# A change to a kernel

A Trainium2 kernel in Tile. Each change is traced through the code before it is run; then its result is given, and at the end why.

## The inputs

From the reference program:

~~~python
D_MODEL = 1024
BATCH = 1
SEQ = 512
DEPTH = 2
NORM_EPS = 1e-6
N_MOD = 6
Q_BLOCK = 128
NEG_INF = -1e30
SSD_HEADS = 16
SSD_HEAD_DIM = 64
SSD_INNER = SSD_HEADS * SSD_HEAD_DIM
SSD_STATE = 128
SSD_GROUPS = 2
SSD_CONV = 4
SSD_CONV_CH = SSD_INNER + 2 * SSD_GROUPS * SSD_STATE
SSD_CHUNK = 128
MLA_HEADS = 8
MLA_Q_RANK = 384
MLA_KV_RANK = 256
MLA_NOPE = 64
MLA_ROPE = 32
MLA_V = 64
ROPE_THETA = 10000.0
GLA_HEADS = 4
GLA_DK = 128
GLA_DV = 256
GLA_GATE_RANK = 16
GLA_GATE_NORM = 16.0
GLA_CHUNK = 64
NSA_HEADS = 8
NSA_GROUPS = 2
NSA_HEAD_DIM = 64
NSA_CMP_BLOCK = 32
NSA_CMP_STRIDE = 16
NSA_CMP_HIDDEN = 256
NSA_SEL_BLOCK = 64
NSA_N_SEL = 16
NSA_WINDOW = 512
NSA_FORCE = 1e4
FFN_HIDDEN = -(-8 * D_MODEL // (3 * 256)) * 256
L0_SIZES = (SSD_INNER, SSD_CONV_CH, SSD_HEADS, MLA_Q_RANK, MLA_KV_RANK, MLA_ROPE)
L0_IN = sum(L0_SIZES)
L0_CAT = SSD_INNER + MLA_HEADS * MLA_V
L1_IN = sum(L1_SIZES)
L1_CAT = GLA_HEADS * GLA_DV + NSA_HEADS * NSA_HEAD_DIM
DEPTH_2 = 1
def setup_inputs(seed=0):
    out = dict(first_inputs(seed))
    for name, value in second_inputs(seed + 1).items():
        if name != "x":
            out[name + "_2"] = value
    for name, value in third_inputs(seed + 2).items():
        if name != "x":
            out[name + "_3"] = value
    return out
def setup_inputs(seed=0):
    import zlib
    import numpy as np
    out = dict(_drawn_inputs(seed))
    spreads = {}
    factors = {'l0_q_a_norm_g': 3.103}
    for name, (base, spread) in spreads.items():
        noise = np.random.default_rng([zlib.crc32(name.encode()), seed]).standard_normal(out[name].shape)
        drawn = base * np.exp(spread * noise) if base else spread * noise
        out[name] = jnp.asarray(drawn.astype(out[name].dtype))
    for name, factor in factors.items():
        out[name] = (out[name] * factor).astype(out[name].dtype)
    return out
~~~

## The kernel

This version passes the check below. Parts that the changes do not touch are left out, as marked.

~~~python
import collections
from contextlib import ExitStack, contextmanager, nullcontext
import numpy as np
import concourse.bass as bass
import concourse.tile as tile
from concourse import mybir
from concourse._compat import with_exitstack
F32 = mybir.dt.float32
F32R = mybir.dt.float32r
I32 = mybir.dt.int32
U32 = mybir.dt.uint32
AF = mybir.ActivationFunctionType
# ... lines 13 to 20 left out
HALVES = (slice(0, T // 2), slice(T // 2, T))
# ... lines 22 to 36 left out
L0_SLOTS = dict(s4=18, xd=2, xdd=1, st=2)
# ... lines 38 to 41 left out
class Core:
    def __init__(self, ctx, tc, a, offs):
# ... lines 44 to 46 left out
        self.cpool, self.wpool, self.tpool, self.hpool = pool("cpool"), pool("wpool"), pool("tpool"), pool("hpool")
# ... lines 48 to 56 left out
        self.mark, self.st, self.pace = None, "a", None
    def load_consts(self, group, queue=None):
        self.consts(group, self.cpool.tile([128, self.a[group].shape[1]], F32, name=group), queue)
        if group == "vec":
            self.vec = self.groups.pop(group)
        else:
            self.ident = self.c("ident")
# ... lines 64 to 68 left out
    def consts(self, group, t=None, queue=None):
        if t is None:
            t = self.s4([128, self.a[group].shape[1]])
# ... lines 72 to 83 left out
    def nm(self, s):
        self.n += 1
        return f"{s}_{self.n}"
    @contextmanager
    def psum(self, **banks):
        with self.tc.tile_pool(name=self.nm("ps"), bufs=1, space=PSUM) as self.xpool:
# ... lines 90 to 97 left out
    def stream(self, st):
        was, self.st = self.st, st
        yield
        self.st = was
    def tmp(self, shape=(128, T), dt=F32):
        return self.spool.tile(list(shape), dt, tag="t" + self.st, name=self.nm("t" + self.st), bufs=self.tmps[self.st])
    def small(self, shape, tag="sm", bufs=8):
        tag += self.st
        return (self.spool if bufs == 1 else self.tpool).tile(list(shape), F32, tag=tag, name=self.nm(tag), bufs=bufs)
    def ps(self, shape=(128, T), st=None):
        st = st or self.st
        st = "a" if st == "d" else st
        return self.xpool.tile(list(shape), F32, tag="p" + st, name=self.nm("p" + st), bufs=self.banks[st])
    def pg(self):
        return self.pp.tile([128, T], F32, tag="pg", name=self.nm("pg"), bufs=2)
    def s4(self, shape=(128, 2, T), dt=F32, tag="s4"):
        return self.spool.tile(list(shape), dt, tag=tag, name=self.nm(tag), bufs=self.nslots[tag] if isinstance(self.nslots, dict) else self.nslots)
    def fa(self, dt=F32, tag="s4"):
        tiles = {}
# ... lines 117 to 123 left out
    def h4(self, i, dt=F32):
        i %= 8
        t = self.hslots[i]
        if t is None or dt != F32R or t.dtype != F32R:
            self.hslots[i] = t = self.hpool.tile([128, 2, T], dt, tag=f"h{i}", name=self.nm("h"), bufs=1)
        return t
    def ha(self, slots, dt=F32):
        tiles = {}
# ... lines 132 to 148 left out
        at = self.tc.cur_priority
# ... lines 150 to 157 left out
        at = self.tc.cur_priority
# ... lines 159 to 164 left out
        at = self.tc.cur_priority
# ... lines 166 to 172 left out
    def wtiles(self, src, blocks):
        nc, n = self.nc, blocks * 128
        raw, hi, lo = (self.wpool.tile([128, 1024], dt, tag=t, name=self.nm(t), bufs=b)[:, :n] for t, dt, b in (("wraw", F32, WB[0]), ("whi", F32R, WB[1]), ("wlo", F32R, WB[1])))
        o = raw
        if len(src.shape) == 4:
            o, src = raw.rearrange("p (m k n) -> p m k n", m=src.shape[0], n=128), src.rearrange("m p k n -> p m k n")
        else:
            o = raw.rearrange("p (k n) -> p k n", k=src.shape[1])
# ... lines 181 to 184 left out
    def wload(self, w, m0, nm, k0, nk):
        out, per = [], max(1, 8 // nk)
        for m in range(0, nm, per):
            n = min(per, nm - m)
# ... lines 189 to 195 left out
        mm(ps, wh, xl, start=False, stop=False)
        self.mm_mark = mm(ps, wl, xh, start=False, stop=last)
        return i
    def gemm(self, w, x, evac, m0=0, nm=None, wide=0, tail=0):
        nm = w.shape[0] - m0 if nm is None else nm
        n = 0
        if wide:
            n = min(3 if getattr(x, "halved", False) else max(4, wide), nm)
            self.gemm_wide(w, x, evac, m0, n)
        for g in range(n, nm - tail, 2):
            self.gemm_group(w, x, evac, m0 + g, min(2, nm - tail - g))
        if tail:
            self.gemm_tail(w, x, evac, m0 + nm - tail, tail)
    def gemm_group(self, w, x, evac, m0, n):
        nk, at = w.shape[2], self.tc.cur_priority
        pss = [self.pg() for _ in range(n)]
# ... lines 212 to 219 left out
    def gemm_tail(self, w, x, evac, m0, n):
        nk = w.shape[2]
        ws = [self.wload(w, m0, n, k0, min(8, nk - k0)) for k0 in range(0, nk, 8)]
        hooks = {HOOK0: f for f in evac.chain}
        for half in HALVES:
            pss = [self.pg() if half.start == 0 or n == 1 else self.ps(st="a") for _ in range(n)]
# ... lines 226 to 238 left out
    def gemm_wide(self, w, x, evac, m0, n):
        nk = w.shape[2]
        pss = [self.pg() if i < 2 else self.ps(st="ab"[i > 3]) for i in range(n)]
        halves = HALVES if getattr(x, "halved", False) else [slice(0, T)]
# ... lines 243 to 267 left out
    def gemm_tok(self, w, x, evac, n0=0, n=None):
        nc = self.nc
        nk, at = w.shape[1], self.tc.cur_priority
        n = w.shape[2] if n is None else n
        pss = [self.pg() if j < 2 else self.ps(st="a") for j in range(4)]
# ... lines 273 to 290 left out
    def split(self, hi, lo, src, scale=None):
# ... lines 292 to 299 left out
    def sq_acc(self, acc, src, first, scale=1.0):
# ... lines 301 to 303 left out
        else:
            s = self.tmp()[:, : src.shape[-1]]
            nc.scalar.activation(s, src, AF.Square, scale=scale)
            nc.vector.tensor_add(acc, acc, s)
    def tok_sums(self, tiles, p=None, first=True, last=True):
# ... lines 309 to 313 left out
    def pow_rstd(self, p, n, eps, pool=False):
        nc = self.nc
        w = p.shape[-1]
# ... lines 317 to 323 left out
        for _ in range(3):
# ... lines 325 to 328 left out
    def rstd_tok(self, tiles, n, eps=EPS, pool=False):
# ... lines 330 to 334 left out
    def bcast_to(self, p, r, j0):
        for j in range(j0, j0 + r.shape[-1]):
            self.nc.tensor.matmul(p[:, j * 128 : j * 128 + 128], r[:, j - j0 : j - j0 + 1].to_broadcast([128, 128]), self.ident, start=True, stop=True)
    def rstd(self, tiles, n, eps=EPS, pool=False):
# ... lines 339 to 348 left out
    def norm_h(self, r, x, gain, shift=None, update=None, h=None, half=slice(0, T)):
# ... lines 350 to 352 left out
        for k in range(KD):
# ... lines 354 to 364 left out
            else:
                self.mark = nc.scalar.activation(hi, t, AF.Identity, bias=shift(k))
                nc.vector.scalar_tensor_tensor(lo, t, shift(k), hi.bitcast(F32), ALU.add, ALU.subtract)
        return h
    def set_rows(self, h):
        if getattr(h, "rtok", None) is not None:
            h.rows = self.spool.tile([128, T], F32, name=self.nm("rows"))
# ... lines 372 to 377 left out
        held = {}
# ... lines 379 to 393 left out
        evac, after = end()
# ... lines 395 to 399 left out
def _cols(w, idx):
    idx = np.asarray(idx)
    assert len(idx) % 128 == 0
    k = w.shape[0] // 128
# ... lines 404 to 407 left out
def _all(w):
    return _cols(w, np.arange(w.shape[1]))
def _tok(w):
    return _f(w.reshape(-1, 128, w.shape[1]).transpose(1, 0, 2))
def _pv(a):
    return a.reshape(-1, 128).T
def _rows(a, at, n=128):
    out = np.zeros((n, a.shape[1] if a.ndim > 1 else 1), a.dtype)
    out[at : at + a.shape[0]] = a.reshape(a.shape[0], -1)
    return out
def _taps(w):
    t, c = w.shape
# ... lines 420 to 431 left out
WEIGHTS = {
    "xT": lambda i: _f(i["x"][0].T.reshape(8, 128, 512).transpose(1, 0, 2)),
    "pos": lambda i: _f(i["positions"]),
# ... lines 435 to 563 left out
CST = {
    "ident": _grid(lambda p, u: p == u, 128),
    "ones": _grid(lambda p, u: p >= 0, 1),
    "rows": _grid(lambda p, u: u // 4 == u % 4, 16),
    "mhalf": _grid(lambda p, u: np.full(p.shape, -0.5), 1),
# ... lines 569 to 606 left out
def _offsets(parts):
    out, at = {}, 0
    for name, a in parts.items():
        out[name] = (at, a.shape[1])
        at += a.shape[1]
# ... lines 612 to 621 left out
class Layer0:
    def l0_rope(self, tab):
        nc = self.nc
        pi = self.tmp(dt=I32)
        nc.scalar.dma_start(pi, self.a["pos"].partition_broadcast(128))
# ... lines 627 to 641 left out
    def conv_evac(self, out, ps, w, taps, bias=None):
        nc = self.nc
        if bias is None:
            nc.scalar.activation(out, ps, AF.Copy, scale=w(taps - 1))
        else:
            nc.scalar.activation(out, ps, AF.Identity, scale=w(taps - 1), bias=bias)
        for s in range(1, taps):
            nc.vector.scalar_tensor_tensor(out[:, s:], ps[:, : T - s], w(taps - 1 - s), out[:, s:], ALU.mult, ALU.add)
    def silu_half(self, out, u):
        nc = self.nc
        t = self.tmp()[:, : u.shape[-1]]
        nc.scalar.activation(t, u, AF.Tanh)
        nc.vector.scalar_tensor_tensor(out, t, 1.0, u, ALU.add, ALU.mult)
    def softplus(self, out, x, shape):
        nc = self.nc
        e = self.tmp(shape)
        nc.scalar.activation(e, x, AF.Abs)
        nc.scalar.activation(e, e, AF.Exp, scale=-1.0)
        nc.scalar.activation(e, e, AF.Ln, bias=1.0)
        nc.vector.scalar_tensor_tensor(out, x, 0.0, e, ALU.max, ALU.add)
    def scan128(self, out, x):
        for t in (slice(c, c + 128) for c in range(0, T, 128)):
            self.nc.vector.tensor_tensor_scan(out[:, t], self.c("rst128")[: x.shape[0]], x[:, t], 0.0, ALU.mult, ALU.add)
    def attn_scores(self, q, k, w, bias, l, m=None):
        nc = self.nc
        s = self.ps()
        nc.tensor.matmul(s[:, :w], q, k, start=True, stop=True)
        p = self.tmp()
        m = self.small([128, 1], tag="m") if m is None else m
        nc.vector.tensor_tensor_reduce(p[:, :w], s[:, :w], bias, -1.0, 3e38, ALU.add, ALU.min, m)
        nc.scalar.activation(p[:, :w], p[:, :w], AF.Exp, bias=m, scale=-1.0, accum_out=l)
        return p
    def attn_pv(self, o, p, w, v, even=True):
        nc = self.nc
        nb = w // 128
        pt = self.ps()
        for b in range(nb):
            nc.tensor.transpose(pt[:, b * 128 : b * 128 + 128], p[:, b * 128 : b * 128 + 128], self.ident)
        st = self.tmp()
        if even:
            nc.scalar.activation(st[:, :w], pt[:, :w], AF.Copy)
        else:
            nc.vector.tensor_copy(st[:, :w], pt[:, :w])
        for b in range(nb):
            nc.tensor.matmul(o, st[:, b * 128 : b * 128 + 128], v(b), start=b == 0, stop=b == nb - 1)
    def pipeline(self, units, steps=1):
        live = []
        for u in [*units, *[None] * steps]:
            live = [g for g in [u, *live] if g is not None and next(g, live) is not live]
        assert not live
# ... lines 692 to 694 left out
    def l0_body(self, h, end):
# ... lines 696 to 706 left out
        def ev_a(m, ps):
# ... lines 708 to 720 left out
            else:
                nc.scalar.activation(dtr, ps[:16], AF.Identity, bias=self.v("l0_dtb")[:16])
# ... lines 723 to 775 left out
        ev, after = end()
# ... lines 777 to 780 left out
    def l0_attention(self, qh, kh, vt):
        nc = self.nc
        po, l = {}, {}
        def unit(i, hd):
            w, blk = 128 * (i + 1), slice(i * 128, i * 128 + 128)
            if hd == 0:
                po[i], l[i] = self.ps(), self.small([128, 8], tag="l")
            p = self.attn_scores(qh(hd)[:, blk], kh(hd)[:, :w], w, self.c("cmask")[:, T - w :], l[i][:, hd : hd + 1])
            yield
            self.attn_pv(po[i][:, hd * 64 : hd * 64 + 64], p, w, lambda b: vt(b)[:, hd * 64 : hd * 64 + 64], hd % 2)
            if hd == 7:
                li, o = l.pop(i), po.pop(i)
                nc.vector.tensor_scalar(li, li, 1e-30, None, ALU.max)
                nc.vector.reciprocal(li, li)
                ot = self.tmp()
                nc.vector.tensor_mul(ot.rearrange("p (h d) -> p h d", d=64), o.rearrange("p (h d) -> p h d", d=64), li.unsqueeze(2).to_broadcast([128, 8, 64]))
                self.attn_out(qh, ot, blk)
        self.pipeline(unit(i, hd) for i in range(4) for hd in range(8))
    def attn_out(self, out, ot, blk):
        nc = self.nc
        p = self.ps()
        for j in range(4):
            nc.tensor.transpose(p[:, j * 128 : j * 128 + 128], ot[:, j * 128 : j * 128 + 128], self.ident)
# ... lines 804 to 806 left out
    def l0_ssd(self, xbc, zs, misc, cs, fill):
# ... lines 808 to 811 left out
        nc.scalar.activation(al, self.v("l0_alog")[:16], AF.Exp)
        nc.vector.tensor_scalar(adt, dt, al, -1.0, ALU.mult, ALU.mult)
        self.scan128(cs, adt)
        pt = self.ps()
        for c in range(4):
            nc.tensor.transpose(pt[:, c * 16 : c * 16 + 16], dt[:, c * 128 : c * 128 + 128], self.ident[:16, :16])
            nc.tensor.transpose(pt[:, 64 + c * 16 : 80 + c * 16], cs[:, c * 128 : c * 128 + 128], self.ident[:16, :16])
        dc = misc[:, 64:192]
        nc.vector.tensor_copy(dc, pt[:, :128])
        dtT, csT = (dc[:, i * 64 : i * 64 + 64].rearrange("p (c h) -> p c h", h=16) for i in range(2))
        pl = self.ps()
        nc.tensor.matmul(pl[:, :64], self.ident[:, 127:128].to_broadcast([128, 128]), dc[:, 64:], start=True, stop=True)
        ecl, dec = misc[:, 192:256], misc[:, 256:320]
        nc.scalar.activation(ecl, pl[:, :64], AF.Exp)
        nc.vector.tensor_sub(dec, pl[:, :64], dc[:, 64:])
        nc.scalar.activation(dec, dec, AF.Exp)
        ecl, dec = (x.rearrange("p (c h) -> p c h", h=16) for x in (ecl, dec))
        h8 = lambda ap: ap.rearrange("p (h d) -> p h d", d=64)
        by4 = lambda ap: ap.rearrange("p (h l) -> p h l", l=128)
        xds, xdds, bgs, sts = {}, {}, {}, {}
        def chunk(c):
            blk = slice(c * 128, c * 128 + 128)
            xd, bg = self.s4([128, 1024], tag="xd"), self.tmp()
            xds[c], bgs[c] = xd, bg
            p = self.ps()
            for g in range(2):
                nc.tensor.matmul(p[:, g * 128 : g * 128 + 128], xbc(8 + g)[:, blk], xbc(10 + g)[:, blk], start=True, stop=True)
                if c < 3:
                    nc.tensor.transpose(p[:, 256 + g * 128 : 384 + g * 128], xbc(8 + g)[:, blk], self.ident)
            nc.vector.tensor_mul(by4(bg[:, :256]), by4(p[:, :256]), self.c("tri").unsqueeze(1).to_broadcast([128, 2, 128]))
            if c < 3:
                nc.scalar.activation(bg[:, 256:], p[:, 256:], AF.Copy)
            for q in range(2):
                p = self.ps()
                for i in range(4):
                    self.pe_mark = nc.tensor.transpose(p[:, i * 128 : i * 128 + 128], xbc(q * 4 + i)[:, blk], self.ident)
                nc.vector.tensor_mul(h8(xd[:, q * 512 : q * 512 + 512]), h8(p), dtT[:, c, q * 8 : q * 8 + 8].unsqueeze(2).to_broadcast([128, 8, 64]))
            if c < 3:
                xdds[c] = self.s4([128, 1024], tag="xdd")
                nc.gpsimd.tensor_tensor(h8(xdds[c]), h8(xd), dec[:, c].unsqueeze(2).to_broadcast([128, 16, 64]), op=ALU.mult)
        def state(c):
            bg, xdd, new = bgs[c], xdds.pop(c), self.s4([128, 1024], tag="st")
            sts[c] = new
            if c:
                nc.gpsimd.tensor_tensor(h8(new), h8(sts[c - 1]), ecl[:, c].unsqueeze(2).to_broadcast([128, 16, 64]), op=ALU.mult)
            for g in range(2):
                gs = slice(g * 512, g * 512 + 512)
                p = self.ps()
                self.pe_mark = nc.tensor.matmul(p, bg[:, 256 + g * 128 : 384 + g * 128], xdd[:, gs], start=True, stop=True)
                if c == 0:
                    nc.scalar.activation(new[:, gs], p, AF.Copy)
                else:
                    nc.vector.tensor_add(new[:, gs], new[:, gs], p)
        def unit(c, b):
            blk, g = slice(c * 128, c * 128 + 128), b // 2
            if b == 0:
                fill(c)
                if c < 3:
                    state(c)
            if b == 2 and c < 3:
                chunk(c + 1)
            bc = self.ps()
            for i in range(4):
                hd = 4 * b + i
                nc.tensor.matmul(bc[:, i * 128 : i * 128 + 128], self.ident[:16, hd : hd + 1].to_broadcast([16, 128]), cs[:, blk], start=True, stop=True)
            e = self.tmp()
            nc.vector.tensor_sub(by4(e), by4(bc), csT[:, c, 4 * b : 4 * b + 4].unsqueeze(2).to_broadcast([128, 4, 128]))
            nc.vector.tensor_scalar(e, e, 0.0, None, ALU.min)
            nc.scalar.activation(e, e, AF.Exp)
            nc.vector.tensor_mul(by4(e), by4(e), bgs[c][:, g * 128 : g * 128 + 128].unsqueeze(1).to_broadcast([128, 4, 128]))
            if c:
                ce = self.tmp()
# ... lines 884 to 890 stand in the diff
                nc.tensor.matmul(o, xds[c][:, hd * 64 : hd * 64 + 64], e[:, i * 128 : i * 128 + 128], start=True, stop=c == 0)
                if c:
                    self.pe_mark = nc.tensor.matmul(o, sts[c - 1][:, hd * 64 : hd * 64 + 64], ce[:, i * 128 : i * 128 + 128], start=False, stop=True)
            for i in range(2):
                y = xbc(2 * b + i)[:, blk]
                nc.vector.scalar_tensor_tensor(y, y, self.v("l0_dskip", 2 * b + i), yp[:, i * 128 : i * 128 + 128], ALU.mult, ALU.add)
            if c == 3:
                nc.vector.tensor_tensor(xbc.pair(b), xbc.pair(b), zs.pair(b), op=ALU.mult)
        chunk(0)
        self.pipeline(unit(c, b) for c in range(4) for b in range(4))
class Layer1:
    def l1_mixer(self, h, end):
        with self.phase("l1", 22, L1_RES):
            return self.l1_body(h, end)
    def l1_body(self, h, end):
        nc, a = self.nc, self.a
        win = a["l1_in"]
        self.consts("cst1")
        gl = self.s4()
        glr, gk2 = gl[:64, 0], gl[:16, 1]
        nc.sync.dma_start(gk2, a["l1_gk2"])
        nq, kv, gqk, gg, bs = self.fa(), self.fa(), self.fa(), self.fa(), self.fa()
        def ev(m, ps):
            if m == 0:
                nc.scalar.activation(glr[:16], ps[:16], AF.Copy)
                nc.scalar.activation(glr[32:56], ps[32:56], AF.Tanh, scale=0.5)
            elif m < 5:
                nc.scalar.activation(nq(m - 1), ps, AF.Copy, scale=self.c("qscale")[:, m - 1 : m])
            elif m < 9:
                nc.vector.tensor_copy(kv(m - 5), ps)
            elif m < 13:
                nc.scalar.activation(gqk(m - 9), ps, AF.Copy, scale=128**-0.5)
            elif m < 17:
                nc.scalar.activation(gqk(m - 9), ps, AF.Copy)
            else:
                nc.scalar.activation(gg(m - 17), ps, AF.Copy, scale=0.5)
                self.silu_half(gg(m - 17), gg(m - 17))
        self.gemm(win, h, ev, 0, 9, wide=True)
        vt = self.s4([128, 4, 256])
        self.gemm_tok(a["l1_v"], self.tok(h), lambda j, ps: nc.vector.tensor_copy(vt[:, j], ps))
        with self.stream("b"):
            wins = [self.nsa_windows(kv(i)) for i in range(2)]
        self.gla_decays(bs, glr, gk2)
        prep = self.nsa_prep(glr, wins)
        for m in range(9, 17, 2):
            self.gemm(win, h, ev, m, 2)
            with self.stream("b"):
                nsa = next(prep)
        gv = [self.s4([128, 1024]) for _ in range(4)]
        for q in range(2):
            self.gemm_tok(a["l1_gv"], self.tok(h), lambda j, ps: nc.vector.tensor_copy(gv[j][:, q * 512 : q * 512 + 512], ps), q * 512, 512)
        self.gemm(win, h, ev, 17, 8)
        self.consts("cst1b")
        with self.stream("b"):
            self.nsa(nq, kv, vt, *nsa)
        self.gla(bs, gqk, gv, gg)
        om, yh = self.parts(), self.parts("h")
        for j in range(4):
            self.split(om.hi(j), om.lo(j), nq(j))
# ... lines 950 to 952 left out
        ev, after = end()
# ... lines 954 to 973 left out
    def l1_compress(self, r, w1, hs):
        nc = self.nc
        pss = self.ps()
        for k0 in (0, 8):
            for m in range(2):
                raw = self.wpool.tile([128, 8, 128], F32, tag="wraw", name=self.nm("wc"), bufs=WB[0])
# ... lines 980 to 988 left out
    def nsa_prep(self, glr, wins):
# ... lines 990 to 993 left out
        hk, hv = (misc[:, 384 + 0 : 512].rearrange("p (m n) -> p m n", m=2) for _ in range(2))
        nc.vector.tensor_scalar(glr[32:56], glr[32:56], 0.5, 0.5, ALU.mult, ALU.add)
        p = self.ps()
        for i in range(4):
            nc.tensor.transpose(p[:, i * 24 : i * 24 + 24], glr[32:56, i * 128 : i * 128 + 128], self.ident[32:56, 32:56])
# ... lines 999 to 1015 left out
        for q in range(4):
            r = slice(q * 32, q * 32 + 32)
            nc.vector.tensor_copy(vc[r, :, q * 64 : q * 64 + 64], p[r, :128].rearrange("p (g d) -> p g d", d=64))
        yield gt, kc, vc
    def nsa(self, nq, kv, vt, gt, kc, vc):
        nc = self.nc
        cd = self.c("cdist").rearrange("p (i n) -> p i n", n=32)
        ots, pos, ls = self.fa(), {}, {}
        def compressed(i):
            blk = slice(i * 128, i * 128 + 128)
            ps = [self.ps(), self.ps()]
            for j in range(4):
                for g in range(2):
                    r = slice(g * 64, g * 64 + 64)
# ... lines 1030 to 1038 left out
            nc.scalar.activation(sc, sc, AF.Exp)
            yield
            nc.vector.tensor_reduce(l, sc, axis=AX.X, op=ALU.add)
            pt = self.ps()
            for g in range(2):
                nc.tensor.transpose(pt[:, g * 128 : g * 128 + 128], sc[:, g * 4 : g * 4 + 4].rearrange("p h n -> p (h n)"), self.ident)
            st = self.tmp()
            nc.vector.tensor_copy(st[:, :256], pt[:, :256])
            po = self.ps()
            for g in range(2):
                nc.tensor.matmul(po[:, g * 256 : g * 256 + 256], st[:, g * 128 : g * 128 + 128], vc[:, g], start=True, stop=True)
            self.nsa_gate(ots(i), po, l, gt[:, i], 0, None)
        def full(i, b, j):
            w, blk = 128 * (i + 1), slice(i * 128, i * 128 + 128)
            if j == 0:
                ls[i, b] = self.small([128, 8], tag="l")
            s, p = [self.ps() for _ in range(2)], [self.tmp() for _ in range(2)]
            m, ms = self.small([128, 2], tag="m"), self.small([128, 2], tag="m")
            for g in range(2):
                r = slice(g * 64, g * 64 + 64)
                nc.tensor.matmul(s[g][:, :w], nq(j)[r, blk], kv(2 + b)[r, :w], start=True, stop=True)
            for g in range(2):
                nc.vector.tensor_tensor_reduce(p[g][:, :w], s[g][:, :w], self.c("ndist")[:, T - w :], -1.0, 3e38, ALU.add, ALU.min, m[:, g : g + 1])
            nc.vector.tensor_mul(ms, m, self.c("slope")[:, j::4])
            for g in range(2):
                h = 4 * g + j
                nc.scalar.activation(p[g][:, :w], p[g][:, :w], AF.Exp, bias=ms[:, g : g + 1], scale=-(2.0 ** -(h + 1)), accum_out=ls[i, b][:, h : h + 1])
            yield
            if j == 0:
                pos[i, b] = self.ps()
            for g in range(2):
                h = 4 * g + j
                self.attn_pv(pos[i, b][:, h * 64 : h * 64 + 64], p[g], w, lambda kb: vt[:, kb, b * 128 + g * 64 : b * 128 + g * 64 + 64], g)
            if j == 3:
                self.nsa_gate(ots(i), pos.pop((i, b)), ls.pop((i, b)), gt[:, i], 1 + b, ots(i))
# ... lines 1074 to 1078 left out
        self.pipeline(units)
# ... lines 1080 to 1088 left out
    def gla_decays(self, bs, glr, gk2):
        nc, es = self.nc, []
        for hd in range(4):
# ... lines 1092 to 1094 left out
            nc.scalar.activation(bs(hd), p, AF.Identity, bias=self.v("l1_bgk", hd))
            nc.scalar.activation(e, bs(hd), AF.Abs)
            last = nc.scalar.activation(e, e, AF.Exp, scale=-1.0)
            es.append(e)
        with self.tc.issue_after(last.ins):
            for e in es:
                nc.scalar.activation(e, e, AF.Ln, bias=1.0)
        for hd, e in enumerate(es):
            nc.vector.scalar_tensor_tensor(e, bs(hd), 0.0, e, ALU.min, ALU.subtract)
            self.scan128(bs(hd), e)
    def gla(self, bs, gqk, gv, gg):
# ... lines 1106 to 1111 left out
        def level(hd, lev):
            b, q, k = bs(hd), gqk(hd), gqk(4 + hd)
# ... lines 1114 to 1116 left out
            if lev < 7:
# ... lines 1118 to 1124 left out
                nc.scalar.activation(f, f, AF.Exp, scale=-S)
                for x, s in ((k, slice(0, hs)), (q, slice(hs, 2 * hs))):
# ... lines 1127 to 1129 left out
            pa = self.pg()
            if lev == 7:
                for c in range(4):
                    nc.tensor.matmul(ch(pa, c), ch(k, c), ch(q, c), start=True, stop=True)
                nc.vector.tensor_mul(at, c4(pa), self.ident.unsqueeze(1).to_broadcast([128, 4, 128]))
# ... lines 1135 to 1140 left out
        def across(hd):
            b, q, k = bs(hd), gqk(hd), gqk(4 + hd)
# ... lines 1143 to 1145 left out
            nc.scalar.activation(qe, b, AF.Exp, scale=S)
# ... lines 1147 to 1150 left out
            nc.scalar.activation(kd, kd, AF.Exp, scale=-S)
# ... lines 1152 to 1154 left out
            for c in range(3):
                nc.tensor.transpose(ch(pk, c), ch(kd, c), self.ident)
            nc.scalar.activation(kt[:, :384], pk[:, :384], AF.Copy)
            st = self.h4(3 * hd + 2).rearrange("p a t -> p (a t)")[:, :768].rearrange("p (c v) -> p c v", c=3)
            for c in range(3):
                p = self.ps()
                nc.tensor.matmul(p[:, :256], ch(kt, c), gv[c][:, hd * 256 : hd * 256 + 256], start=True, stop=True)
                if c == 0:
                    nc.scalar.activation(st[:, 0], p[:, :256], AF.Copy)
                else:
                    nc.vector.scalar_tensor_tensor(st[:, c], st[:, c - 1], eb[:, c : c + 1], p[:, :256], ALU.mult, ALU.add)
            yield
            sq = []
            for v in range(2):
                o = self.ps()
                for c in range(4):
                    nc.tensor.matmul(ch(o, c), gv[c][:, hd * 256 + v * 128 : hd * 256 + v * 128 + 128], ch(at, c), start=True, stop=c == 0)
                    if c:
                        nc.tensor.matmul(ch(o, c), st[:, c - 1, v * 128 : v * 128 + 128], ch(qe, c), start=False, stop=True)
# ... lines 1174 to 1183 left out
        for hd in range(4):
            units += [level(hd, lev) for lev in (7, *range(7))] + [across(hd)]
        self.pipeline(units, 2)
class Block2:
# ... lines 1188 to 1201 left out
    def b2_body(self, h, end):
# ... lines 1203 to 1205 left out
        ca, cc, held = self.fa(), self.fa(), {}
# ... lines 1207 to 1220 left out
        at = self.parts()
# ... lines 1222 to 1245 left out
        def ev_b(b, m, first=False):
            def f(_, ps):
# ... lines 1248 to 1255 left out
            self.gemm(a["b2_attn"], at, ev_b(0, m, True), m, 1)
            self.gemm(a["b2_sc"], sc, ev_b(1, m), m, 1)
        cf = self.parts()
        self.b2_conf_norm(cc, cf)
        for m in range(0, KD, 2):
            self.gemm(w, h, ev_g, 58 + m, 2)
            self.gemm(a["b2_conf"], cf, lambda i, ps: ev_b(i % 2, i)(i, ps), m, 2)
        mh = self.parts()
        for m in range(KD):
            nc.scalar.activation(mh.hi(m), mx(m), AF.Copy, scale=0.5)
            nc.vector.scalar_tensor_tensor(mh.lo(m), mx(m), 0.5, mh.hi(m).bitcast(F32), ALU.mult, ALU.subtract)
        ev, after = end()
        self.gemm(a["b2_o"], mh, ev, wide=True)
        with self.stream("b"):
            return after()
    def b2_conv(self, out, x, j):
        nc = self.nc
        tap = lambda i: self.v("b2_cw", j * 31 + i)
        nc.scalar.activation(out, x, AF.Identity, scale=tap(30), bias=self.v("b2_cb", j))
        for s in range(1, 31):
            nc.vector.scalar_tensor_tensor(out[:, s:], x[:, : T - s], tap(30 - s), out[:, s:], ALU.mult, ALU.add)
    def b2_conf_norm(self, cc, cf):
        nc = self.nc
        m = self.small([128, 8], tag="rs")[:, :4]
        nc.vector.tensor_scalar(m, self.tok_sums([cc(j) for j in range(6)]), 1.0 / 768, None, ALU.mult)
        mu, acc = self.bcast_tok(m), self.tmp()
        for j in range(6):
            nc.vector.tensor_sub(cc(j), cc(j), mu)
            self.sq_acc(acc, cc(j), j == 0)
        r = self.rstd([acc], 768)
        hg = self.small([128, 12], tag="hg", bufs=1)
        nc.vector.tensor_scalar(hg[:, :6], self.v("b2_lg"), 0.5, None, ALU.mult)
        nc.vector.tensor_scalar(hg[:, 6:], self.v("b2_lb"), 0.5, None, ALU.mult)
        for j in range(6):
            u = cc(j)
            nc.vector.tensor_mul(u, u, r)
            nc.scalar.activation(u, u, AF.Identity, scale=hg[:, j : j + 1], bias=hg[:, 6 + j : 7 + j])
            self.silu_half(u, u)
            self.split(cf.hi(j), cf.lo(j), u)
    def b2_attention(self, w, h, at):
        nc, a = self.nc, self.a
        ml = self.small([128, 2, 3, 4, 4], tag="ml", bufs=1)
        nm, ls = ml[:, 0], ml[:, 1]
        ob, qs, ks, vs, bs, pos = [], [], [], [], [], {}
        def project(g):
            q, k, v, bias = self.s4(), self.s4(), self.s4([128, 4, 256]), self.s4([128, 4, 256])
            for l, t in ((qs, q), (ks, k), (vs, v), (bs, bias)):
                l.append(t)
            def ev(m, ps):
                i = (m - 12) % 4
                o = (q, k)[i // 2][:, i % 2]
                if g:
                    o, ps = o.rearrange("p (r l) -> p r l", r=4), ps.rearrange("p (l r) -> p r l", r=4)
                nc.scalar.activation(o, ps, AF.Copy, scale=1.0 if i // 2 else 0.125)
            self.gemm(w, h, ev, 12 + 4 * g, 4)
            if g:
                nc.sync.dma_start(v, self.vd[g - 1].rearrange("(l r) n -> l r n", r=4))
            else:
                self.gemm_tok(a["b2_v"], self.tok(h), lambda j, ps: nc.scalar.activation(v[:, j], ps, AF.Copy), 0, 256)
            wd = 256 if g == 0 else 128
            for hd in range(4):
                nc.vector.tensor_scalar(bias[:, hd, :wd], self.c(f"d{g}"), -float(2.0 ** (-8.0 * (4 * g + hd + 1) / 12)), None, ALU.mult)
        def unit(g, j, t):
            q, k, v = qs[g][:, t, j * 128 : j * 128 + 128], ks[g][:, t], vs[g]
            vb = max(j - 1, 0) if g == 0 else j
            k, wd = k[:, vb * 128 : (j + 1) * 128], (j + 1 - vb) * 128
            o = 256 - wd if g == 0 else 0
            s, p = [self.ps() for _ in range(2)], self.tmp()
            for e in range(2):
                r = slice(e * 64, e * 64 + 64)
                nc.tensor.matmul(s[e][:, :wd], q[r], k[r], start=True, stop=True)
            for e in range(2):
                hd = 2 * t + e
                m, pe = nm[:, g, j, hd : hd + 1], p[:, e * wd : e * wd + wd]
                nc.vector.tensor_tensor_reduce(pe, s[e][:, :wd], bs[g][:, hd, o : o + wd], -1.0, 3e38, ALU.add, ALU.min, m)
                nc.scalar.activation(pe, pe, AF.Exp, bias=m, scale=-1.0, accum_out=ls[:, g, j, hd : hd + 1])
            yield
            if t == 0:
                pos[g, j] = self.ps()
                if j == 0:
                    ob.append(self.s4([128, 4, 256]))
            nb = wd // 128
            pt, st = self.ps(), self.tmp()
            for b in range(2 * nb):
                nc.tensor.transpose(pt[:, b * 128 : b * 128 + 128], p[:, b * 128 : b * 128 + 128], self.ident)
            if t:
                nc.scalar.activation(st[:, : 2 * wd], pt[:, : 2 * wd], AF.Copy)
            else:
                nc.vector.tensor_copy(st[:, : 2 * wd], pt[:, : 2 * wd])
            for e in range(2):
                hd = 2 * t + e
                for b in range(nb):
                    nc.tensor.matmul(pos[g, j][:, hd * 64 : hd * 64 + 64], st[:, (e * nb + b) * 128 : (e * nb + b) * 128 + 128], v[:, vb + b, hd * 64 : hd * 64 + 64], start=b == 0, stop=b == nb - 1)
            if t:
                nc.scalar.activation(ob[g][:, j], pos.pop((g, j))[:, :256], AF.Copy)
        self.b2_values(h)
        for g in range(3):
            project(g)
            with self.stream("b"):
                self.pipeline(unit(g, j, t) for j in range(4) for t in range(2))
        with self.stream("b"):
            self.b2_merge(ob, nm, ls, at)
    def b2_merge(self, ob, nm, ls, at):
        nc = self.nc
        ml = [self.s4() for _ in range(3)]
        mt, lt = [t[:4, 0] for t in ml], [t[:4, 1] for t in ml]
        for src, dst in ((nm, mt), (ls, lt)):
            for g in range(3):
                p = self.ps()
                for j in range(4):
                    nc.tensor.transpose(p[:4, j * 128 : j * 128 + 128], src[:, g, j], self.ident)
                o, i = dst[g], p[:4]
                if g:
                    o, i = o.rearrange("p (l r) -> p r l", r=4), i.rearrange("p (r l) -> p r l", r=4)
                nc.vector.tensor_copy(o, i)
        mm = self.tmp([4, T])
        nc.vector.tensor_tensor(mm, mt[0], mt[1], op=ALU.min)
        nc.vector.tensor_tensor(mm, mm, mt[2], op=ALU.min)
        for g in range(3):
            nc.vector.tensor_sub(mt[g], mm, mt[g])
            nc.scalar.activation(mt[g], mt[g], AF.Exp)
            nc.vector.tensor_mul(lt[g], lt[g], mt[g])
        nc.vector.tensor_add(mm, lt[0], lt[1])
        nc.vector.tensor_add(mm, mm, lt[2])
        nc.vector.reciprocal(mm, mm)
        p = self.ps()
        for g in range(3):
            nc.vector.tensor_mul(mt[g], mt[g], mm)
            for j in range(4):
                i = g * 16 + j * 4
                nc.tensor.transpose(p[:, i : i + 4], self.b2_sub(mt[g], g, j), self.ident[:4, :4])
        cf = self.small([128, 48], tag="cf", bufs=1)
        nc.vector.tensor_copy(cf, p[:, :48])
        for g in range(3):
            o = ob[g].rearrange("p j (h d) -> p (j h) d", d=64)
            nc.vector.tensor_mul(o, o, cf[:, g * 16 : g * 16 + 16].unsqueeze(2).to_broadcast([128, 16, 64]))
        for f in range(2):
            p = self.ps()
            for g in range(3):
                for j in range(4):
                    nc.tensor.matmul(self.b2_sub(p, g, j), ob[g][:, j, f * 128 : f * 128 + 128], self.ident, start=g + j == 0, stop=g == 2, skip_group_check=True)
            self.split(at.hi(f), at.lo(f), p)
class Block3:
    def shift_evac(self, out, ps, i):
        nc = self.nc
        nc.scalar.activation(out, ps, AF.Copy, scale=self.omu[:, i : i + 1])
        nc.vector.scalar_tensor_tensor(out[:, 1:], ps[:, : T - 1], self.v("b3_mu", i), out[:, 1:], ALU.mult, ALU.add)
    def head_tok(self, src):
        nc = self.nc
        p = self.ps()
        for j in range(4):
            nc.tensor.matmul(p[:, 2 * j : 2 * j + 2], src[:, j * 128 : j * 128 + 128], self.c("hsel"), start=True, stop=True)
        return p[:, :8]
    def head_rstd(self, src, n, eps):
        return self.head_bcast(self.pow_rstd(self.head_tok(src), n, eps))
    def head_bcast(self, r):
        nc = self.nc
        e = self.tmp()
        nc.vector.tensor_copy(e.rearrange("p (a b) -> p a b", b=64), r.unsqueeze(2).to_broadcast([128, 8, 64]))
        p = self.ps()
        for j in range(4):
            sl = slice(j * 128, j * 128 + 128)
            nc.tensor.matmul(p[:, sl], e[:, sl], self.ident, start=True, stop=True)
# ... lines 1419 to 1428 left out
    def b3_body(self, h, end):
# ... lines 1430 to 1432 left out
        for g in ("cst3", "cst3b"):
            n = a[g].shape[1]
# ... lines 1435 to 1447 left out
        def ev_s(m, ps):
            if m == 0:
                nc.gpsimd.memset(ab, 0.0)
                nc.scalar.activation(ab[:4], ps[:4], AF.Identity, bias=self.v("b3_dtb")[:4])
# ... lines 1452 to 1464 left out
        ry, gq = self.fa(), [self.fa() for _ in range(3)]
# ... lines 1466 to 1517 left out
        ev, after = end()
# ... lines 1519 to 1521 left out
    def rwkv_in(self, w, h, j):
        x = self.fa(tag="s" + self.st)
# ... lines 1524 to 1528 left out
    def rwkv(self, x, j, lora, lt, gs, half, oka, ry):
        nc = self.nc
        kappa = float(np.exp(-0.5))
        H = [slice(0, 64), slice(64, 128)]
        st = "s" + self.st
        E = self.spool.tile([128, 8, 3, 64], F32, tag="rE", name=self.nm("rE"), bufs=2)
        pl, rk = self.small([128, 8], tag="pl", bufs=1), self.small([128, 8], tag="rk", bufs=1)
        r, k, v, s, al, kk, cs, e = (x(i) for i in range(8))
        cols = slice(128 * j, 128 * j + 128)
        p = self.ps()
        nc.tensor.matmul(p, lora[:64, 0, cols], lt[:64], start=True, stop=True)
        nc.scalar.activation(s, p, AF.Tanh, scale=0.5, bias=half[:, j : j + 1])
        nc.scalar.activation(s, s, AF.Identity, scale=0.5, bias=0.5)
        p = self.ps()
        nc.tensor.matmul(p, lora[64:, 0, cols], lt[64:], start=True, stop=True)
        nc.scalar.activation(al, p, AF.Tanh, scale=0.5, bias=half[:, 4 + j : 5 + j])
        sq = self.tmp()
        nc.scalar.activation(kk, k, AF.Copy, scale=self.v("b3_kk", j))
        nc.scalar.activation(sq, kk, AF.Square)
        nc.vector.tensor_mul(kk, kk, self.head_rstd(sq, 1, 1e-6))
        for c in range(8):
            t = slice(64 * c, 64 * c + 64)
            nc.vector.tensor_tensor_scan(cs[:, t], self.c("rst64"), s[:, t], 0.0, ALU.mult, ALU.add)
        nc.vector.tensor_sub(s, cs, s)
        nc.scalar.activation(s, s, AF.Exp, scale=-kappa)
        for o, y, z in zip(self.slots(E, lambda e: 1), self.halves(kk), self.halves(s)):
            nc.vector.tensor_mul(o, y, z)
        nc.scalar.activation(e, cs, AF.Exp, scale=-kappa)
# ... lines 1557 to 1559 left out
        nc.scalar.activation(e, cs, AF.Exp, scale=kappa)
        nc.vector.scalar_tensor_tensor(kk, al, 1.0, kk, ALU.add, ALU.mult)
        BK = self.s4([128, 8, 2, 64], tag=st)
        for o, y, z in zip(self.slots(BK, lambda e: e), self.halves(kk), self.halves(e)):
            nc.vector.scalar_tensor_tensor(o, y, -0.5, z, ALU.mult, ALU.mult)
        nc.scalar.activation(al, al, AF.Identity, scale=half[:, 8 + j : 9 + j], bias=oka[:, j : j + 1])
# ... lines 1566 to 1572 left out
        MM = [self.s4([128, 8, 128], tag=st) for _ in range(2)]
        for b in range(2):
            p = [self.ps() for _ in range(2)]
# ... lines 1576 to 1582 left out
        G, Z = (self.s4([128, 8, 128], tag=st) for _ in range(2))
        for dst, src in ((Z, lambda c: E[:, c, 1 - c % 2 : 3 - c % 2]), (G, lambda c: BK[:, c])):
            for b in range(2):
                p = self.ps()
                for q in range(4):
                    nc.tensor.transpose(p[:, q * 128 : q * 128 + 128], src(4 * b + q).rearrange("p s t -> p (s t)"), self.ident)
                nc.scalar.activation(dst[:, 4 * b : 4 * b + 4].rearrange("p c t -> p (c t)"), p, AF.Copy)
        sysc, outc = [slice(64, 128), slice(0, 64)], [slice(0, 64), slice(64, 128)]
        AB = lambda hp, c: MM[hp][H[c % 2], c, sysc[c % 2]]
        AK = lambda hp, c: MM[hp][H[1 - c % 2], c, sysc[c % 2]]
        XX = self.s4([128, 2, 8, 64], tag=st)
# ... lines 1594 to 1598 left out
        q32 = [slice(0, 32), slice(64, 96)]
# ... lines 1600 to 1623 left out
        for c in range(8):
# ... lines 1625 to 1628 left out
            else:
                nc.scalar.activation(Sl, S, AF.Copy, scale=pl[:, c : c + 1])
                pu = [self.ps() for _ in range(2)]
# ... lines 1632 to 1656 left out
        nc.scalar.activation(y, y, AF.Identity, scale=self.v("b3_lw", j), bias=self.v("b3_lb", j))
# ... lines 1658 to 1667 left out
    def invert(self, X, XT, LT, both):
        nc = self.nc
        H = [slice(0, 64), slice(64, 128)]
# ... lines 1671 to 1693 left out
        a, b = ([slice(64 * e + 32 * i, 64 * e + 32 * i + 32) for e in range(2)] for i in range(2))
        A, B = slice(0, 32), slice(32, 64)
# ... lines 1696 to 1721 left out
    def gdn_decays(self, ab):
# ... lines 1723 to 1726 left out
        nc.scalar.activation(al, self.v("b3_alog")[:4], AF.Exp)
# ... lines 1728 to 1730 left out
        for c in range(4):
            nc.tensor.transpose(p[:, c * 36 : c * 36 + 36], ab[:36, c * 128 : c * 128 + 128], self.ident[:36, :36])
# ... lines 1733 to 1736 left out
        nc.tensor.matmul(p[:, :144], self.ident[:, 127:128].to_broadcast([128, 128]), gb.rearrange("p c h -> p (c h)"), start=True, stop=True)
        gl = p[:, :144].rearrange("p (c h) -> p c h", h=36)[:, :, :4]
        sc = self.small([128, 4, 4, 4], tag="gsc", bufs=1)
        egl, kds, egc, nb = (sc[:, i] for i in range(4))
        nc.scalar.activation(egl, gl, AF.Exp)
        nc.vector.tensor_sub(kds, gl, gcT)
        nc.scalar.activation(kds, kds, AF.Exp)
        nc.scalar.activation(egc, gcT, AF.Exp)
        nc.vector.tensor_scalar(nb, beta, -1.0, None, ALU.mult)
        return gcT, beta, egl, kds, egc, nb
    def gdn(self, heads, gq, dec, ab, gz):
        nc = self.nc
        gcT, beta, egl, kds, egc, nb = dec
        H = [slice(0, 64), slice(64, 128)]
        by = lambda x: x.rearrange("p (c t) -> p c t", t=128)
        ch = lambda x, c: x[:, c * 128 : c * 128 + 128]
        tag = "s" + self.st
        LT, AT, XF = (self.fa(tag=tag) for _ in range(3))
# ... lines 1755 to 1757 left out
        for i, hd in enumerate(heads):
# ... lines 1759 to 1767 left out
            nc.tensor.matmul(pb, self.ident[:4, hd : hd + 1].to_broadcast([4, 128]), ab[:4], start=True, stop=True)
# ... lines 1769 to 1771 left out
            nc.scalar.activation(e, e, AF.Exp)
            nc.scalar.activation(eq, pb, AF.Exp)
# ... lines 1774 to 1778 left out
            for c in range(4):
                nc.vector.scalar_tensor_tensor(ch(LT(i), c), ch(p, c), nb[:, c, hd : hd + 1], ch(es, c), ALU.mult, ALU.mult)
# ... lines 1781 to 1785 left out
            for x, o in ((k, kt(i)), (v, vt(i))):
                p = self.ps()
                for c in range(4):
                    nc.tensor.transpose(ch(p, c), ch(x, c), self.ident)
# ... lines 1790 to 1795 left out
        q32 = [slice(0, 32), slice(64, 96)]
        self.invert(X, XT, lambda e, s, a=False: LT(s // 4).rearrange("p (c t) -> p c t", t=128)[q32[e] if a else H[e], s % 4, H[e]], True)
        pw, pxt, W = self.ps()[H[1]], self.ps()[H[0]], self.tmp()[H[1]]
        for s in range(8):
            sl = slice(s * 64, s * 64 + 64)
            nc.tensor.matmul(pw[:, sl], cut(LT(s // 4), 0, 1)[:, s % 4], X[H[0], s], start=True, stop=True)
        nc.scalar.activation(W, pw, AF.Copy)
        for s in range(8):
            sl = slice(s * 64, s * 64 + 64)
# ... lines 1805 to 1810 left out
        for i, hd in enumerate(heads):
# ... lines 1812 to 1824 left out
        for c in range(4):
            po = self.ps()
            for i, hd in enumerate(heads):
                u, o = ch(U(i), c), ch(po, i)
                if c:
                    p = self.ps()
                    nc.tensor.matmul(p[:, :128], ch(WK(i), c), S[:, i], start=True, stop=True)
                    nc.vector.scalar_tensor_tensor(u, p[:, :128], nb[:, c, hd : hd + 1], u, ALU.mult, ALU.add)
# ... lines 1833 to 1843 left out
        for hd in heads:
# ... lines 1845 to 1849 left out
class Net(Core, Layer0, Layer1, Block2, Block3):
    def ada_unit(self, layer, m):
        nc = self.nc
        for i in (m, m + 1):
            w = self.apool.tile([128, D], F32, tag="wa", name=self.nm("wa"), bufs=1)
# ... lines 1855 to 1928 left out
    def end_gated(self, layer, gate, which, norm, tail, own=True):
        def end():
# ... lines 1931 to 1937 left out
            e = self.tpool.tile([128, 16], F32, tag="e", name=self.nm("e"), bufs=1)
# ... lines 1939 to 1951 left out
            def ev(m, ps, half=slice(0, T)):
# ... lines 1953 to 1970 left out
                if m == KD - 2 and tail == 1:
                    ev.chain = [lambda: others(slice(0, T))]
            def add(t, q, w=None, cols=slice(0, T)):
# ... lines 1974 to 1978 left out
            def last(ps, half, js):
# ... lines 1980 to 1999 left out
                def norm_y():
                    for i, c in enumerate(js):
                        nc.tensor.transpose(q[:, :, c], r[0][:, i * 128 : i * 128 + 128], self.ident[:4, :4])
# ... lines 2003 to 2085 left out
    def end_last(self, out):
        nc = self.nc
        x, acc, sums = self.x_load(), [], {}
        def ev(m, ps, half=slice(0, T)):
# ... lines 2090 to 2128 left out
    def out_sums(self, acc, key, m, src, scale=1.0):
# ... lines 2130 to 2177 left out
def kernel(**inputs):
# ... lines 2179 to 2184 left out
    for name, v in arrays.items():
        args[name] = nc.dram_tensor(f"in_{name}_dram", v.shape, mybir.dt.from_np(v.dtype), kind="ExternalInput").ap()
# ... lines 2187 to 2192 left out
~~~

## The check

Each version is built for the chip and then run in the instruction-level simulator with its race detector on. The run must end, and the outputs must be finite and agree with the reference within bounds. A version can fail by a data race, a semaphore race, a deadlock, NaN or inf, wrong values, a read of memory that it has not written, or a refusal by the build. The simulator fills memory that was never written with NaN and refuses most reads of bytes that still belong to an earlier tile. Tile gives a tile its slot at its first write; tiles of one tag take their slots in the order in which the code first writes them, while other ready work may be reordered; a deadlock over slots is found when the kernel is built. The race detector takes semaphore waits and drains, with what follows from them, as order. Queue order serves between TensorE's matmuls and transposes, except in the row-tile case below; on another engine it does not order a compute instruction's write after an earlier compute instruction's read, whatever the distance. It also counts as data races, when nothing orders them, two engines on one PSUM bank and 32-partition quadrant, reads included; two matmuls from different row tiles of one tiling mode into one bank and quadrant; and two Pool instructions in which different Q7 cores both read or both write the same 16 partitions, the cores being counted from each operand's start partition. A wait on an engine's compute instruction covers its earlier compute instructions. Most reads of SBUF or PSUM bytes last written under another tensor's name are refused, padding included.

## Change 1, to the kernel above

~~~diff
--- before.py
+++ after.py
@@ -884,7 +884,7 @@
                 nc.scalar.activation(ce, bc, AF.Exp)
                 nc.gpsimd.tensor_tensor(by4(ce), by4(ce), xbc(10 + g)[:, blk].unsqueeze(1).to_broadcast([128, 4, 128]), op=ALU.mult)
             yield
-            yp = self.pg()
+            yp = self.ps()
             for i in range(4):
                 hd = 4 * b + i
                 o = yp[(i % 2) * 64 : (i % 2) * 64 + 64, (i // 2) * 128 : (i // 2) * 128 + 128]
~~~

### Trace

1. There is one hunk, in `unit(c, b)` of `l0_ssd`, after the `yield`: `yp = self.pg()` becomes `yp = self.ps()`. The tile leaves PSUM tag `pg` (pool `pp`, 2 bufs) and joins tag `"p" + st` in `xpool`, with `self.banks[st]` bufs. No index, operand or instruction changes.

2. Shape. `pg` gives `[128, T]` F32, and `ps` with its default gives the same `(128, T)` F32, T = 512, which is 2 KiB or one bank. The widest use is `(i // 2) * 128 + 128` = 256 columns, on partitions 0-63 and 64-127. Both pools already exist with fixed bufs, so no bank is added. If the stream is `d`, `ps` maps it to `a`, a tag the same function already uses. This closes on the `ps` definition.

3. Can the tag run out of slots? `pipeline` with steps=1 builds `[u, *live]`, so the new unit runs its first half before the old unit runs its second.
   - First trips: `chunk(0)` takes p (products, transposes), then two p for q = 0, 1. Unit (0,0) then runs `fill(0)`, `state(0)` with two p, and `bc`, and stops at the yield.
   - Next: unit (0,1) takes its `bc` up to the yield, then unit (0,0) resumes and takes `yp`.
   - Middle: unit (1,2) calls `chunk(2)` with three p, takes `bc`, then unit (1,1) takes `yp`.
   - Last: the trailing `None` lets unit (3,3) take `yp` alone.

4. Does any of these tiles stay live across a later allocation? `bc` is read by `tensor_sub(by4(e), by4(bc), ...)` and, for c > 0, by `activation(ce, bc, AF.Exp)`, both before the yield. After the yield only `e` and `ce`, SBUF tiles, are used. Each chunk p is consumed by its multiply or Copy before the next `self.ps()`, and each state p by the Copy or `tensor_add`. `yp` is consumed by the two `scalar_tensor_tensor` lines in the same half. So every release depends on code that comes earlier than the next allocation of the tag, even with one buf. The earlier `pt` and `pl` end at `tensor_copy(dc, ...)` and `tensor_sub(dec, pl...)`.

5. Could readers of `yp` need something behind it in slot order? They need `y = xbc(...)`, `l0_dskip` and `yp`. Its matmuls need `xds[c]`, `e`, `sts[c - 1]` and `ce`. For unit (0,3), resumed after unit (1,0)'s first half, `xds[0]` was made in `chunk(0)`. For unit (1,0), `sts[0]` was made by `state(0)`, and `chunk(1)` ran in unit (0,2). All of them are first written earlier in the code, using p tiles already ahead of this `yp`. No backward edge appears.

6. `fill(c)` is passed in and its body is left out. Any `pg` use there now meets fewer competitors. Any `ps` tile it keeps open would have to coexist already with `bc`, the state tiles and the chunk tiles. Whether it keeps one cannot be read; the printed lines show none.

7. Accumulation bits. For c > 0 each `o` gets `start=True, stop=c == 0` and then at once `start=False`. i = 0 writes partitions 0-63, columns 0-127; i = 1 writes 64-127, the same columns; i = 2 returns to 0-63, columns 128-255. The Trainium skill's PSUM page says a first matmul clears bits over the whole bank on the quadrants written, and keeps the data. Group i = 0 is complete before i = 2 clears its bits, so its sum stays. Old bits from a previous `bc` in the bank are cleared by each start as well.

8. New neighbours in a bank: `bc` is written with K = 16 from `self.ident[:16, ...]`, a small row tile, whereas `yp` uses K = 128. Two matmuls from different row tiles of one tiling mode into one bank and quadrant need more than queue order. The slot passes on only after `bc`'s Vector and Scalar readers, and those readers wait on the `bc` matmuls. The first `yp` matmul therefore starts after completed writes. In the reverse direction, the next `bc` in that slot waits on the Vector reads of `yp`, which waited for all eight (or four) matmuls. The order is carried by semaphores, so the row-tile question closes.

9. Stale or unwritten reads: the reads are `yp[:, i * 128 : i * 128 + 128]` for i = 0, 1, columns 0-255 on all 128 partitions. The four `o` regions cover exactly that. Columns 256-511, last written under another tile's name, are never read. The readers are on VectorE with one PSUM input (`yp`); `y` and the scalar are in SBUF, so no Pool operand touches PSUM.

10. Weighing: no fault is found. The riskiest access is the first `yp` matmul into a slot that `bc` held, closed by the fact that all `bc` reads stand before `yield`. The remaining risk is the unseen `fill`, in the form of a slot deadlock. The forecast is that the changed version passes, with only pacing altered.

Verdict before the run: it passes the check (chance of passing: 93 in 100).

### Result

The version deadlocked.

~~~text
DeadlockException: Deadlock detected!
Tile e_958_5069 (needed by I-5070, InstMemset from kernel.py::1940) is waiting for a slot of tag 'e' of pool 'tpool' (bufs=1); all of that tag's slots are held by e_574_2639.
Tile st_495_2237 (needed by I-2238, InstTensorTensor from kernel.py::856) is waiting for a slot of tag 'st' of pool 'l0' (bufs=2); all of that tag's slots are held by st_428_1881, st_459_2043.
Tile pa_498_2245 (needed by I-2246, InstMatmult from kernel.py::876) is waiting for a slot of tag 'pa' of pool 'ps_1' (bufs=2); all of that tag's slots are held by pa_496_2239, pa_497_2242.
Tile whi_595_2733 (needed by I-2736, InstActivation from kernel.py::294) is waiting for a slot of tag 'whi' of pool 'wpool' (bufs=4); all of that tag's slots are held by whi_522_2362, whi_525_2368, whi_589_2673, whi_592_2679.
Tile wraw_603_2798 (needed by I-2801, InstDMACopy from kernel.py::181) is waiting for a slot of tag 'wraw' of pool 'wpool' (bufs=3); all of that tag's slots are held by wraw_594_2732, wraw_597_2738, wraw_600_2792.
If the tiles on a line above must be live at the same time, raise bufs= for their tag or give some of them another tag.
  line 2188, in kernel: with tile.TileContext(nc) as tc:
~~~

## Trying a fix

The `st` line stops at `state(2)`: `st_495` needs a slot, but `st` has two, held by `st_428` (`sts[0]`) and `st_459` (`sts[1]`). `sts[0]` is last read by the second half of unit (1,3), which `pipeline` runs after unit (2,0)'s first half. That first half takes `pa_496` and `pa_497` for `state(2)`; their `tensor_add` readers need `st_495`. Then `bc`, `pa_498`, waits, and unit (1,3)'s `yp` stands behind it. The change put `yp` in this `pa` queue, closing the circle that `pg` left open. The `e`, `whi` and `wraw` lines likely follow from it. A repair must let unit (1,3)'s `yp` come before `state(2)`. Moving `state(c)` behind the `yield` does so and costs no SBUF, unlike a third `st` slot. `state(0)` and `state(1)` move alike.

~~~diff
--- before.py
+++ after.py
@@ -867,6 +867,4 @@
             if b == 0:
                 fill(c)
-                if c < 3:
-                    state(c)
             if b == 2 and c < 3:
                 chunk(c + 1)
@@ -885,4 +883,6 @@
                 nc.gpsimd.tensor_tensor(by4(ce), by4(ce), xbc(10 + g)[:, blk].unsqueeze(1).to_broadcast([128, 4, 128]), op=ALU.mult)
             yield
+            if b == 0 and c < 3:
+                state(c)
             yp = self.ps()
             for i in range(4):
~~~

`state(c)` now follows unit (c-1,3)'s second half, so the old `st` slot can be freed before the state's `pa` tiles are taken. It still precedes unit (c,2), whose `chunk(c + 1)` needs the single `xdd` slot for c < 2, and every reader of `sts[c]`. Slot counts and arithmetic stay. `bgs[c]` already lives until unit (c,3). The remaining risk is the unseen `fill`, with its ordering against `pe_mark`, and a later deadlock that the first one hid. Chance of passing: 88 in 100.

The patched version passed the check.

The run confirms that ordering `state(c)` behind the preceding unit's second half closes the deadlock, and that the unseen `fill` brings no second one; the patched version was not run on a chip. It cures the fault and keeps `yp` in `ps`. It gives up the early place of the state work: `state(0)` and `state(1)` move too, though two `st` slots suffice for them. No other printed place needs mending. The try's word "must" was too strong: by the printed code a third `st` slot would open the same circle, if SBUF has room for it; that was not run.

## Why change 1 failed

The rule is in the check text: tiles of one tag are first written in code order, so a later tile cannot pass an earlier one that waits for a slot. `L0_SLOTS` gives `st=2`, and the message gives `pa` two bufs. In the original kernel `self.pg()` kept `yp` out of this tag's order, so the state's PSUM tiles could wait without holding up unit (1,3).

On a chip. The build stops while the instructions are being ordered, so no program exists and nothing reaches a chip.

The trace in hindsight. Step 4 went wrong: "every release depends on code that comes earlier than the next allocation of the tag, even with one buf". It took a tile whose reader stands before the next `self.ps()` in the code as released, without asking what the consumer waits for. `nc.vector.tensor_add(new[:, gs], new[:, gs], p)` writes a tile whose own tag can be full.

Step 3 walked the trips around units (0,0), (1,2) and (3,3), but never (2,0), the first unit where a third `st` tile is asked for. Step 5 checked what feeds `yp` at the change from c = 0 to 1, where the second `st` slot is still free, so its "No backward edge appears" did not cover c = 2. `L0_SLOTS` was printed, and `"ab"[i > 3]` in `gemm_wide`, giving tag `a` tiles 2 and 3, hinted at two banks.

Steps 6 and 10 put the deadlock risk in `fill`. The patched version leaves `fill(c)` where it was, moves only `state(c)`, and passes.

To carry over. When a tile moves to a tag shared with other stages of a software pipeline, follow each earlier tile's reader to the slot its own output needs. Do this at each trip where that output's tag can be full, and check whether freeing it needs the moved tile. The circle closes when the earlier tiles that wait hold every slot the moved tile could take, or when one ahead of it in the tag's order cannot get a slot.
